# A change to a kernel

A Trainium2 kernel in raw Bass. Each change is traced through the code before it is run; then its result is given, and at the end why.

## The inputs

From the reference program:

~~~python
D_MODEL = 1024
BATCH = 1
SEQ = 512
DEPTH = 1
DEC_BATCH = 8
DEC_SEQ = 8
PAST_LEN = 4096
PAGE_SIZE = 128
MIX_WIDTH = D_MODEL
SGU_WIDTH = MIX_WIDTH // 2
CONV_WIDTH = MIX_WIDTH - SGU_WIDTH
SGU_HEADS = 4
SGU_HEAD_DIM = SGU_WIDTH // SGU_HEADS
CHUNK = 128
CONV_K = 31
MEM_TOKENS = 256
X_HEADS = 4
X_HEAD_DIM = D_MODEL // X_HEADS
FFN_DIM = 4 * D_MODEL
IN_COLS = 2 * SGU_WIDTH + 2 * CONV_WIDTH
EPS = 1e-6
kernel_name = 'hymba_sgu_conformer_macaron_decoder_step'
_drawn_inputs = setup_inputs
def setup_inputs(seed: int = 0) -> dict:
    key = jax.random.key(seed)
    ks = iter(jax.random.split(key, 48))
    def nrm(shape, scale):
        return jax.random.normal(next(ks), shape, jnp.float32) * scale
    def gain(shape):
        return 1.0 + nrm(shape, 0.02)
    L = DEPTH
    d = D_MODEL
    return {
        'x_prompt': nrm((BATCH, SEQ, d), 1.0),
        'x_sample': nrm((DEC_BATCH, DEC_SEQ, d), 1.0),
        'mem_prompt': nrm((BATCH, MEM_TOKENS, d), 1.0),
        'cache_mem_k': nrm((L, DEC_BATCH, MEM_TOKENS, X_HEADS, X_HEAD_DIM), 1.0),
        'cache_mem_v': nrm((L, DEC_BATCH, MEM_TOKENS, X_HEADS, X_HEAD_DIM), 1.0),
        'state_conv': nrm((L, DEC_BATCH, CONV_K - 1, CONV_WIDTH), 0.5),
        'ffn1_g_pre': gain((L, d)),
        'ffn1_w_gate': nrm((L, d, FFN_DIM), d ** -0.5),
        'ffn1_w_up': nrm((L, d, FFN_DIM), d ** -0.5),
        'ffn1_w_down': nrm((L, FFN_DIM, d), FFN_DIM ** -0.5),
        'ffn1_g_post': gain((L, d)),
        'mix_g_pre': gain((L, d)),
        'mix_w_in': nrm((L, d, IN_COLS), d ** -0.5),
        'sgu_ln_g': gain((L, SGU_WIDTH)),
        'sgu_ln_b': nrm((L, SGU_WIDTH), 0.02),
        'sgu_w_s': nrm((L, SGU_HEADS, CHUNK, CHUNK), CHUNK ** -0.5),
        'sgu_b_s': 1.0 + nrm((L, SGU_HEADS, CHUNK), 0.02),
        'conv_w': nrm((L, CONV_K, CONV_WIDTH), CONV_K ** -0.5),
        'conv_b': nrm((L, CONV_WIDTH), 0.02),
        'conv_ln_g': gain((L, CONV_WIDTH)),
        'conv_ln_b': nrm((L, CONV_WIDTH), 0.02),
        'mix_w_out': nrm((L, MIX_WIDTH, d), MIX_WIDTH ** -0.5),
        'mix_g_post': gain((L, d)),
        'mem_g': gain((L, d)),
        'xattn_g_pre': gain((L, d)),
        'xattn_w_q': nrm((L, d, X_HEADS * X_HEAD_DIM), d ** -0.5),
        'xattn_w_k': nrm((L, d, X_HEADS * X_HEAD_DIM), d ** -0.5),
        'xattn_w_v': nrm((L, d, X_HEADS * X_HEAD_DIM), d ** -0.5),
        'xattn_w_o': nrm((L, X_HEADS * X_HEAD_DIM, d), (X_HEADS * X_HEAD_DIM) ** -0.5),
        'xattn_g_post': gain((L, d)),
        'ffn2_g_pre': gain((L, d)),
        'ffn2_w_gate': nrm((L, d, FFN_DIM), d ** -0.5),
        'ffn2_w_up': nrm((L, d, FFN_DIM), d ** -0.5),
        'ffn2_w_down': nrm((L, FFN_DIM, d), FFN_DIM ** -0.5),
        'ffn2_g_post': gain((L, d)),
    }
def setup_inputs(seed=0):
    import zlib
    import numpy as np
    out = dict(_drawn_inputs(seed))
    spreads = {}
    factors = {'ffn1_g_pre': 3.885,
     'ffn1_g_post': 5.909,
     'sgu_ln_g': 8.091,
     'sgu_ln_b': 8.57,
     'sgu_b_s': 4.702,
     'conv_b': 4.197,
     'conv_ln_g': 7.084,
     'conv_ln_b': 8.0,
     'mix_g_post': 4.064,
     'mem_g': 2.911,
     'xattn_g_pre': 4.992,
     'xattn_g_post': 18.973,
     'ffn2_g_pre': 28.985,
     'ffn2_g_post': 47.087}
    for name, (base, spread) in spreads.items():
        noise = np.random.default_rng([zlib.crc32(name.encode()), seed]).standard_normal(out[name].shape)
        drawn = base * np.exp(spread * noise) if base else spread * noise
        out[name] = __import__('jax').numpy.asarray(drawn.astype(out[name].dtype))
    for name, factor in factors.items():
        out[name] = (out[name] * factor).astype(out[name].dtype)
    return out
~~~

## The kernel

This version passes the check below. Parts that the changes do not touch are left out, as marked.

~~~python
from contextlib import ExitStack
import concourse.bass as bass
from concourse import mybir
F32 = mybir.dt.float32
F32R = mybir.dt.float32r
ACT = mybir.ActivationFunctionType
ALU = mybir.AluOpType
AX_X = mybir.AxisListType.X
ds = bass.ds
PARTS = 2
PDT = F32R
PRODUCTS = [(0, 0), (0, 1), (1, 0)]
P = 128
D = 1024
KT = D // P
FFN = 4096
SEQ = 512
NB = 8
DEC = 8
T = SEQ + NB * DEC
# ... lines 21 to 23 left out
MEM = 256
MT = MEM // P
# ... lines 26 to 29 left out
TAPS = 31
LEFT = TAPS - 1
GLU_S = LEFT + SEQ
GLU_W = GLU_S + NB * (LEFT + DEC)
EPS = 1e-6
TT = 5
# ... lines 36 to 43 left out
class Plan:
# ... lines 45 to 48 left out
        self.base = {}
    def job_run(self, name, count):
        self.base[name] = (self.jobs, self.n)
        self.jobs += count
        self.n += count
    def use(self, *names):
        for name in names:
            self.aux[name] = (len(self.aux), self.n)
            self.n += 1
def make_plan():
    pl = Plan()
    pl.use("x0", "x1", "gains", "x2", "x3", "x4", "convw", "spatial", "pre1")
    pl.job_run("ffn1", BLOCKS * JOBS_PER_BLOCK)
    pl.use("post1", "pre2")
    pl.job_run("glu0", 4)
    pl.use("state0", "state1", "mem0", "mem1")
    pl.job_run("glu1", 4)
    pl.use("rcol")
# ... lines 67 to 69 left out
    pl.use("vt0")
    pl.job_run("k2", 2)
    pl.job_run("sv2", 1)
    pl.use("vt1")
    pl.job_run("sv3", 1)
    pl.use("vt2")
    pl.job_run("u0", 1)
    pl.use("vt3")
    pl.job_run("u1", 1)
    pl.job_run("u2", 1)
    pl.job_run("u3", 1)
    pl.job_run("k4", 4)
# ... lines 82 to 90 stand in the diff
        for b in (2 * i, 2 * i + 1):
            pl.use(f"kta{b}", f"ktb{b}")
            if b:
                pl.use(f"ss{b - 1}")
        if i:
            pl.use(f"pt{i - 1}")
    pl.use("pt3", "ss7", "pv0", "pv1", "pv2", "sprob", *[f"pv{o}" for o in range(3, 8)], "pvs", "pvt")
# ... lines 98 to 105 stand in the diff
    pl = make_plan()
    y_prompt, y_sample, mem_k_o, mem_v_o, cs_p, cs_s, cv_p, cv_s = out
    w2 = {n: a[n].rearrange("l r c -> (l r) c") for n in (
# ... lines 109 to 115 left out
    with ctx:
        def sb(name, shape, dt=F32):
            return ctx.enter_context(nc.sbuf_tensor(name, shape, dt))
        def views(name, *tiles):
            size = 0
            found = {}
            for group in tiles:
                used = 0
                with ExitStack() as inner:
                    for n, shape, dt in group:
                        found[n] = inner.enter_context(nc.sbuf_tensor(n, shape, dt))
                        words = 1
                        for s in shape[1:]:
                            words *= s
                        used += words
                size = max(size, used)
            sb(name, [P, size])
            return found
# ... lines 134 to 152 left out
        h = sb("h", [P, KT, T])
        raw = sb("raw", [P, RAW, KT, 256])
        rr = views("region_r", [("R", [P, T], F32), ("acc", [P, T], F32)], [("part", [P, 4, HALF], F32)])
        rw = views("region_w", [("wp", [P, 2, PARTS, KT, P], PDT), ("kT", [P, KT, MEM], F32), ("vtok", [P, MT, D], F32)],
                   [("wu", [P, 7, PARTS, KH, P], PDT), ("q13", [P, 2, KH, P], F32)],
                   [("wp_", [P, 2, PARTS, KT, P], PDT), ("b12", [P, PARTS, KH, HALF], PDT)],
                   [("wpv", [P, 2, PARTS, KT, P], PDT), ("v5", [P, MT, D], F32)],
                   [("wp__", [P, 2, PARTS, KT, P], PDT), ("kT_", [P, KT, MEM], F32), ("memT", [P, KT, MEM], F32)],
                   [("wpx", [P, 2, PARTS, KT, P], PDT), ("mix_x", [P, PARTS, KT, P], PDT)],
                   [("w8", [P, 8, KT, P], PDT)])
        R, acc, part = (rr[k] for k in ("R", "acc", "part"))
        wp, kT, vtok, wu, q13, b12, memT, v5 = (rw[k] for k in ("wp", "kT", "vtok", "wu", "q13", "b12", "memT", "v5"))
        above = PARTS * KT * T
# ... lines 166 to 172 stand in the diff
                   [("a1", [P, above], F32), ("sv", [P, TT, SGW], F32), ("glu", [P, CT, GLU_W], F32)],
# ... lines 174 to 180 stand in the diff
                    ("taps1", [P, NB, DEC, TAPS], F32), ("spare1", [P, 8 * T - 2 * SGW - 2 * CW - TAPS * NB * DEC], F32)])
        rf = views("region_f", [("f", [P, KT, T], F32)],
                   [("ps", [P, MT, 2, HEADS, 4 * 40], F32)],
# ... lines 184 to 190 stand in the diff
        f, ps, wsr, graw, cwraw = (rf[k] for k in ("f", "ps", "wsr", "graw", "cwraw"))
        xin, memraw, sv, glu, kring, ytok = (ra[k] for k in ("xin", "memraw", "sv", "glu", "kring", "ytok"))
        sq, sil, psm, os_ = (rt[k] for k in ("sq", "sil", "psm", "os"))
# ... lines 194 to 198 left out
        memjunk = sil[:, :, :].rearrange("p a b -> p (a b)")[:, 0:D]
# ... lines 200 to 205 left out
        t1, t2, k1, k2 = slice(0, HALF), slice(HALF, T), slice(KH, KT), slice(0, KH)
        B11, B12, B21, B22 = f[:, k1, t1], f[:, k1, t2], f[:, k2, t1], f[:, k2, t2]
        ROOTS = {"plain": (1.0, 0), "half": (4.0, 1), "query": (float(D // HEADS), 2)}
        GAINS = ["ffn1_g_pre", "ffn1_g_post", "mix_g_pre", "mix_g_post", "mem_g", "xattn_g_pre",
# ... lines 210 to 213 left out
        NORMED = {"ffn1": ra["ffn_x"], "glu0": rw["mix_x"], "q": ra["q_x"], "ffn2": ra["ffn_x"]}
# ... lines 215 to 256 left out
        gate_out, gate_scaled, k_stored, v_stored = (sem(x) for x in ("gate_out", "gate_scaled", "k_stored", "v_stored"))
# ... lines 258 to 274 left out
        sums["cvar"] = {x: sem(f"cvar_{x}") for x in ("squared", "recip", "summed")}
# ... lines 276 to 292 left out
        stored, y_stored = sem("stored"), sem("y_stored")
# ... lines 294 to 335 left out
        between = (mix_in[0:4] + keys[0:1] + mix_in[4:5] + keys[1:2] + mix_in[5:8] + keys[2:4]
# ... lines 337 to 384 left out
        def _(sp):
# ... lines 386 to 452 left out
            sp.wait_ge(y_stored, 16 * TT)
            sp.wait_ge(stored, 16 * 5)
            sp.wait_ge(k_stored, 16)
            sp.wait_ge(v_stored, 16)
        @block.gpsimd
        def _(pool):
            nc.gpsimd.memset(epst[:, 1:2], 4.0 * EPS).then_inc(eps_set, 1)
            nc.gpsimd.memset(epst[:, 2:3], EPS * (D // HEADS)).then_inc(eps_set, 1)
# ... lines 461 to 466 left out
            for row, rows, src in VECTORS[6:]:
                pool.dma_start(graw[row:row + rows, :], src).then_inc(ld_rest, 16)
# ... lines 469 to 498 left out
            pool.dma_start(lnb[:, :], a["sgu_ln_b"].partition_broadcast(P).rearrange("p l c -> p (l c)")).then_inc(ld_ln, 16)
            pool.dma_start(cs_s[0, :, 0:LEFT - DEC, :], a["state_conv"][0, :, DEC:LEFT, :]).then_inc(stored, 16)
# ... lines 501 to 507 stand in the diff
            wait_freed(pool, "glu")
            pool.dma_start(cs_p[0, 0, :, :], osm[64:64 + LEFT, :]).then_inc(stored, 16)
            pool.dma_start(cs_s[0, :, LEFT - DEC:LEFT, :], osm[0:NB * DEC, :]).then_inc(stored, 16)
            pool.wait_ge(stored, 16 * 5)
            pool.wait_ge(job_done, pl.base["out"][0] + 8)
# ... lines 513 to 518 stand in the diff
                else:
                    wait_aux(pool, f"ktb{b - 4}")
                dst = kring[:, b % 4] if b % 4 < 3 else k3[:, :, :]
                pool.dma_start(dst, ck[b].rearrange("(t p) d -> p t d", p=P)).then_inc(ld_k[b % 4], 16)
            for b in (0, 1, 5, 2, 3, 4):
                if b < 3:
                    wait_aux(pool, f"ktb{4 + b}")
                elif b == 5:
# ... lines 527 to 534 left out
        def _(act):
            def prepare(J, b=0, products=None):
                if isinstance(b, int):
                    J, b = J + JOBS_PER_BLOCK * b, 0
                if is_kv(J) or J >= pl.jobs:
                    return
                s = J // 2
                act.wait_ge(loaded[s % RAW], 16 * (s // RAW + 1) + b * 16 * SLABS_PER_BLOCK // RAW)
                if products:
                    act.wait_ge(*products)
                elif last_user(J) is not None:
                    act.wait_ge(job_done, last_user(J) + 1 + b * JOBS_PER_BLOCK)
                nc.scalar.activation(weights(J)[:, 0], raw[:, s % RAW, :, (J % 2) * P:(J % 2 + 1) * P], ACT.Copy)\
                    .then_inc(whi, 1)
            def copy_job(name, i, dst, cols=None):
# ... lines 550 to 556 left out
                free(nc.scalar.activation(dst if cols else halves(dst), src, ACT.Copy), u)
# ... lines 558 to 562 left out
            def root(name, n_features, kind="plain", beside=None):
                k, col = ROOTS[kind]
# ... lines 565 to 569 left out
                if name != "cvar":
                    root_spread(name)
            def root_spread(name):
                act.wait_ge(spread, NORMS.index(name) + 1)
                if name.startswith("post"):
                    act.wait_ge(*normed_to(name, "scaled", 1))
                elif name in ("pre1", "pre4"):
                    act.wait_ge(normed, 1 if name == "pre1" else KT + 1)
                nc.scalar.activation(R[:, 0:HALF], spread_of(name, 0), ACT.Copy)
                free_aux(nc.scalar.activation(R[:, HALF:T], spread_of(name, 1), ACT.Copy), name)
            def warm(func):
# ... lines 581 to 587 stand in the diff
                    elif t in (1, 3, 5):
                        prepare(t // 2)
                    nc.scalar.activation(dst[:, 0, t], h[:, t], ACT.Copy, scale=gain[g][t]).then_inc(sums[pre]["hi"], 1)
# ... lines 591 to 596 stand in the diff
                prepare(pl.base[job][0] + 4)
            def gates(name, i, func, ahead=False):
                J, u = pl.base[name][0] + i, pl.base[name][1] + i
                for e in range(2):
                    if not ahead:
# ... lines 602 to 604 left out
            def ffn(name, post, beside=None):
                J0, u0 = pl.base[name]
                def b_high(dst, src):
                    nc.scalar.activation(dst, src, ACT.Copy).then_inc(b_hi, 1)
                def high(tile, src):
                    nc.scalar.activation(mid[:, 0, tile], src, ACT.Copy).then_inc(mid_hi, 1)
                def first_pair():
                    act.wait_ge(normed, KT * STAGE[name] + KH)
                    b_high(nb[:, P2, 0], B21)
                    b_high(nb[:, P3, 0], B22)
                    act.wait_ge(normed, KT * (STAGE[name] + 1))
                    b_high(nb[:, P1, 0], B11)
# ... lines 617 to 684 left out
                def first_group(g, b):
# ... lines 686 to 689 left out
                    third_tile()
                    act.wait_ge(job_done, J0 + 8)
                    high_q2(g, b)
# ... lines 693 to 700 stand in the diff
                    high_a11(g, b)
                    high_q13(g, b)
# ... lines 703 to 708 left out
                def groups(g0, b):
                    for g in range(g0, GROUPS):
                        last, after_up = g == GROUPS - 1, g % 2 == 0 and g > g0
# ... lines 712 to 716 left out
                        elif after_up:
# ... lines 718 to 752 left out
                def fourth_tile():
                    wait_use_freed(act, u0 + 7)
                    high(3, sil[:, 1])
# ... lines 756 to 782 left out
            for row, rows, src in VECTORS[:6]:
                act.dma_start(graw[row:row + rows, :], src).then_inc(ld_small, 16)
# ... lines 785 to 802 left out
            def memory_roots():
# ... lines 804 to 808 left out
                act.wait_ge(mem_sq, MT)
                nc.scalar.activation(mss, mss, ACT.Sqrt, scale=1.0 / D, bias=epst[:, 0:1]).then_inc(mem_rt, 1)
# ... lines 811 to 814 left out
            for r in range(2):
# ... lines 816 to 818 left out
                for ct in range(CT):
                    dst = glu[:, ct, GLU_S + 38 * 4 * r:GLU_S + 38 * 4 * (r + 1)].rearrange("p (b k) -> p b k", b=4)[:, :, 0:LEFT]
# ... lines 821 to 882 left out
            act.wait_ge(sv_mv, TT)
# ... lines 884 to 892 left out
            for t in range(CT):
# ... lines 894 to 897 left out
                if t >= 2:
                    act.wait_ge(*normed_to("cvar", "summed", t - 1))
                nc.scalar.activation(sq[:, t % 2], f[:, 4 + t], ACT.Square).then_inc(sums["cvar"]["squared"], 1)
            for t in range(4):
                if t == 1:
                    root("cvar", CW)
                act.wait_ge(gated, t + 1)
                nc.scalar.activation(mid[:, 0, t], sil[:, t % 2], ACT.Copy).then_inc(mid_hi, 1)
            root_spread("cvar")
# ... lines 907 to 909 left out
            for t in range(CT):
                act.wait_ge(act_b, t + 1)
                nc.scalar.activation(mid[:, 0, 4 + t], f[:, 4 + t], ACT.Copy).then_inc(mid_hi, 1)
            for t in range(2):
                copy_job("v4", t, vT[:, 4 + t], MEM)
            for t in range(2, 4):
                copy_job("v4", t, vT[:, 4 + t], MEM)
            def rows_turned(name, rows):
# ... lines 918 to 924 stand in the diff
                    J, u = pl.base[job][0] + t, pl.base[job][1] + t
                    if t < KT - 1:
                        prepare(J + 2)
                    act.wait_ge(job_done, J + 1)
                    square(post, t, slot(u)[:, :, 0:HALF])
                    if t == 0:
                        warm(ACT.Sqrt)
# ... lines 932 to 938 stand in the diff
                    if beside:
# ... lines 940 to 947 stand in the diff
                if t >= 3:
                    prepare(pl.base["q"][0] + t + 2)
                wait_use_freed(act, pl.base["q"][1] + t)
                nc.scalar.activation(qs[:, t].rearrange("p g (b c) -> p g b c", b=4)[:, :, :, 0:DEC],
                                     f[:, t, SEQ:T].rearrange("p (g b k) -> p g b k", g=2, b=4), ACT.Copy).then_inc(qs_ready, 1)
            def keys_turned(b):
                wait_aux(act, f"kta{b}")
                free_aux(nc.scalar.activation(kts[:, b % 2, :, 0:P], eight(aux(f"kta{b}")), ACT.Copy), f"kta{b}")
# ... lines 956 to 961 stand in the diff
                for hd in range(HEADS):
                    if hd % 2 == 0:
                        act.wait_ge(mx_ready, 2 * i + hd // 2 + 1)
                    ins = nc.scalar.activation(prob[:, i % 2, hd], aux(f"sc{i}")[:, hd // 2, (hd % 2) * MEM:(hd % 2 + 1) * MEM],
# ... lines 966 to 975 left out
            def out_high(o):
                wait_aux(act, f"pv{o}")
                ins = nc.scalar.activation(mid[:, 0, o, 0:SEQ], aux(f"pv{o}")[:, 0, :], ACT.Copy)
# ... lines 979 to 996 left out
            nc.scalar.activation(os_[:, 0], aux("pvs")[:, 0, 0:MEM], ACT.Copy).then_inc(os_ready, 1)
# ... lines 998 to 1005 left out
            wait_aux(act, "post4")
# ... lines 1007 to 1014 left out
        def _(dve):
            V = nc.vector
            def prepare(J, b=0):
                if isinstance(b, int):
                    J, b = J + JOBS_PER_BLOCK * b, 0
                if is_kv(J) or J >= pl.jobs:
                    return
                s = J // 2
                dve.wait_ge(whi, prepared(J) + 1 + b * KT)
                V.tensor_tensor(weights(J)[:, 1], raw[:, s % RAW, :, (J % 2) * P:(J % 2 + 1) * P],
                                weights(J)[:, 0].bitcast(F32), ALU.subtract).then_inc(wlo, 1)
# ... lines 1026 to 1036 left out
            def low_part(pre, g, t, dst=n):
                dve.wait_ge(*normed_to(pre, "hi", t + 1))
                V.scalar_tensor_tensor(out=dst[:, 1, t], in0=h[:, t], scalar=gain[g][t], in1=dst[:, 0, t].bitcast(F32),
                                       op0=ALU.mult, op1=ALU.subtract).then_inc(sums[pre]["ready"], 1)
            def post_norm(post, g, pre=None, gpre=None, dst=n, behind=None):
# ... lines 1042 to 1044 left out
                dve.wait_ge(spread, NORMS.index(post) + 1)
                def scaled(t):
                    dst, by = (f[:, t], R[:, :]) if t else (halves(f[:, t]), spread_over(post))
                    V.scalar_tensor_tensor(out=dst, in0=dst, scalar=gain[g][t], in1=by,
                                           op0=ALU.mult, op1=ALU.mult).then_inc(sums[post]["scaled"], 1)
                def added(t):
                    dve.wait_ge(*normed_to(post, "scaled", t + 1))
                    V.tensor_tensor(h[:, t], h[:, t], f[:, t], ALU.add).then_inc(sums[post]["done"], 1)
# ... lines 1053 to 1057 left out
                wait_freed(dve, post)
# ... lines 1059 to 1069 left out
            def pre_sum(pre, job):
                reciprocal(pre)
                prepare(pl.base[job][0] + 3)
                if pre in ("pre1", "pre4"):
                    dve.wait_ge(spread, NORMS.index(pre) + 1)
                else:
                    wait_freed(dve, pre)
# ... lines 1077 to 1082 left out
            def ffn(name, post, g_pre, beside=None):
                J0, u0 = pl.base[name]
                def b_low(k, dst, src):
                    dve.wait_ge(b_hi, 8 * STAGE[name] + k + 1)
                    V.tensor_tensor(dst[:, 1], src, dst[:, 0].bitcast(F32), ALU.subtract).then_inc(b_lo, 1)
                def low(tile, src):
                    dve.wait_ge(mid_hi, HI0[name] + tile + 1)
                    V.tensor_tensor(mid[:, 1, tile], src, mid[:, 0, tile].bitcast(F32), ALU.subtract).then_inc(mid_ready, 1)
# ... lines 1091 to 1093 left out
                def first_pair():
# ... lines 1095 to 1097 left out
                    pre = "pre1" if name == "ffn1" else "pre4"
                    V.scalar_tensor_tensor(out=halves(f[:, 0]), in0=halves(h[:, 0]), scalar=gain[g_pre][0], in1=spread_over(pre),
                                           op0=ALU.mult, op1=ALU.mult).then_inc(normed, 1)
                    wait_freed(dve, pre)
# ... lines 1102 to 1144 left out
                def sum_q13(g, b):
                    s = slab_in(g, b)
                    if not (name == "ffn1" and g == 4 and isinstance(b, int) and b == 0):
                        dve.wait_ge(q2_sum, group_count(name, g - 1, b))
                        dve.wait_ge(q13_lo, group_count(name, g - 1, b))
                    V.tensor_tensor(q13[:, :, :, :], a22_and_a11(s), a21_twice(s), ALU.add).then_inc(q13_sum, 1)
                def low_a11(g, b):
                    dve.wait_ge(a11_hi, group_count(name, g, b))
                    V.tensor_tensor(wu[:, P1, 1], a11_of(group_slab(name, g)), wu[:, P1, 0].bitcast(F32), ALU.subtract)\
                        .then_inc(a11_lo, 1)
# ... lines 1155 to 1203 left out
                def lows(g, b):
                    for e in range(2):
                        tile = g - 1 + e
                        dve.wait_ge(mid_hi, HI0[name] + tile + 1 + b * KT)
                        V.tensor_tensor(mid[:, 1, tile], up_c[:, e], mid[:, 0, tile].bitcast(F32), ALU.subtract)\
                            .then_inc(mid_ready, 1)
                def first_group(g, b):
                    sum_q13(g, b)
                    wait_use_freed(dve, u0 + 4)
                    multiply(6, 0)
                    low_a11(g, b)
# ... lines 1215 to 1217 left out
                    dve.wait_ge(q13_hi, group_count(name, g, b))
                    V.tensor_tensor(wu[:, P7, 1], q13[:, 1], wu[:, P7, 0].bitcast(F32), ALU.subtract).then_inc(q13_lo, 1)
# ... lines 1220 to 1231 stand in the diff
                    seventh()
                    low_a11(g, b)
# ... lines 1234 to 1237 left out
                    low_a11(g + 1, b)
                    low_q4(g, b)
                def groups(g0, b):
                    for g in range(g0, GROUPS):
# ... lines 1242 to 1248 stand in the diff
                        if after_up:
                            multiply_c22(g - 1, b)
# ... lines 1251 to 1267 left out
                        if g + 2 < GROUPS:
                            low_a11(g + 2, b)
# ... lines 1270 to 1337 left out
            def glu_value(g, e):
# ... lines 1339 to 1346 left out
                dst = glu[:, ct, GLU_S:GLU_W].rearrange("p (b k) -> p b k", b=NB)[:, :, LEFT:LEFT + DEC]
# ... lines 1348 to 1353 left out
            def conv(pair, beside):
                for e in range(2):
                    wait_use_freed(dve, pl.base[f"glu{pair}"][1] + 2 + e)
                for k in range(TAPS):
                    for step in beside.get(k, ()):
                        step()
                    done = 2 * (pair * TAPS + k)
                    for e in range(2):
                        ct = 2 * pair + e
                        w = convw[:, ct, k:k + 1]
                        dst, src = f[:, 4 + ct, 0:SEQ], glu[:, ct, k:k + SEQ]
                        if k == 0:
                            V.tensor_scalar(dst, src, w, convb[ct], ALU.mult, ALU.add).then_inc(conv_step, 1)
# ... lines 1367 to 1369 left out
                        else:
                            dve.wait_ge(conv_step, done - 2 + e + 1)
# ... lines 1372 to 1433 left out
            def gated_low(t):
                dve.wait_ge(mid_hi, HI0["mix"] + t + 1)
                V.tensor_tensor(mid[:, 1, t], sil[:, t % 2], mid[:, 0, t].bitcast(F32), ALU.subtract).then_inc(mid_ready, 1)
            dve.wait_ge(ld_bs, 16)
            for t in range(4):
# ... lines 1439 to 1444 left out
                free_aux(V.tensor_tensor(s[:, SEQ:T].rearrange("p (b i) -> p b i", b=NB),
# ... lines 1446 to 1451 left out
                if t == 2:
                    reciprocal("cvar")
            gated_low(3)
# ... lines 1455 to 1466 stand in the diff
                        prepare(pl.base[job][0] + t + 2)
                    add_square(post, t)
                    if t == KT - 2:
                        prepare(pl.base[job][0] + KT + 1)
            project("out", "post2")
            post_norm("post2", "mix_g_post", "pre3", "xattn_g_pre", behind="q")
            pre_sum("pre3", "q")
# ... lines 1474 to 1478 left out
            def keys_turned(b):
                wait_aux(dve, f"ktb{b}")
                free_aux(V.tensor_copy(kts[:, b % 2, :, P:2 * P], eight(aux(f"ktb{b}"))), f"ktb{b}")
            def sample_scores(b):
                wait_aux(dve, f"ss{b}")
                got, sums_of = aux(f"ss{b}")[:, 0, 0:MEM], psm[:, b // 4]
# ... lines 1485 to 1541 left out
            wait_freed(dve, "post4")
# ... lines 1543 to 1545 left out
            for i in range(TT):
# ... lines 1547 to 1552 left out
        def _(pe):
            def job_products(J, u, X, kt):
                for k, (wi, xi) in enumerate(PRODUCTS):
                    for half in range(2):
                        ins = pe.matmul(slot(u)[:, half, 0:HALF], weights(J)[:, wi, kt], X(xi, kt, half),
                                        start=kt == 0 and k == 0, stop=kt == KT - 1 and k == len(PRODUCTS) - 1)
                if kt == KT - 1:
# ... lines 1560 to 1565 left out
            def job(name, i, X, need=None, b=0):
                J, u = start_job(name, i, b)
                for kt in range(KT):
# ... lines 1569 to 1575 stand in the diff
                    wait_slot(pe, u)
                    pe.wait_ge(loaded[s % RAW], 16 * (s // RAW + 1))
# ... lines 1578 to 1583 stand in the diff
            def jobs(name, X, need=None, count=KT, **kw):
                for i in range(count):
                    job(name, i, X, need if i == 0 else None, **kw)
            def turn(name, tiles):
                wait_slot(pe, pl.aux[name][1])
                for dst, src in tiles:
                    m = src.shape[0]
                    ins = pe.transpose(dst, src, ident[0:m, 0:m])
# ... lines 1592 to 1597 left out
            def spread_out(name):
                pe.wait_ge(*normed_to(name, "recip", 1))
                for j in range(4):
                    ins = pe.matmul(spread_of(name, j // 2)[:, j % 2 * FOLD:(j % 2 + 1) * FOLD],
                                    ident[:, j * 32:j * 32 + 1].to_broadcast([P, P]), folded[:, :], start=True, stop=True)
                ins.then_inc(spread, 1)
            def sum_tile(name, t, count, src):
# ... lines 1605 to 1616 left out
            def sum_squares(name, first=None, second=None):
# ... lines 1618 to 1626 left out
                spread_out(name)
# ... lines 1628 to 1633 left out
            def jobs_normed(name, pre, count, src=n, order=ABREAST):
                J, u = pl.base[name]
                def part(i, t):
                    if t == 0:
                        wait_slot(pe, u + i)
# ... lines 1639 to 1645 stand in the diff
                    pe.wait_ge(*normed_to(pre, "ready", t + 1))
                    for i, tile in along[t]:
                        part(i, tile)
                    pe.wait_ge(*normed_to(pre, "squared", t + 1))
                    sum_tile(pre, t, KT, square_of(t))
                for i, t in left[:3]:
                    part(i, t)
                spread_out(pre)
                for i, t in left[3:]:
                    part(i, t)
                for i in range(3, count):
                    job(name, i, half_of(src))
            def ffn(name, pre):
                J0, u0 = pl.base[name]
                def operand(xi, kt, half):
                    k = kt % KH
                    if kt >= KH:
                        return b12[:, xi, k] if half else nb[:, P1, xi, k]
                    return nb[:, P3, xi, k] if half else nb[:, P2, xi, k]
                def product(p, dst, start, marks):
                    for kt in range(KH):
                        for k, (wi, xi) in enumerate(PRODUCTS):
                            ins = pe.matmul(dst[:, 0:HALF], wu[:, p, wi, kt], nb[:, p, xi, kt],
                                            start=start and kt == 0 and k == 0,
                                            stop=kt == KH - 1 and k == len(PRODUCTS) - 1,
# ... lines 1671 to 1713 left out
                def block_of(g0, b):
                    def down_part(J, u, tiles):
                        for kt in tiles:
                            pe.wait_ge(mid_ready, MID0[name] + kt + 1 + b * KT)
# ... lines 1718 to 1745 left out
                def operand_ready(kt):
                    if kt in (0, KH):
                        pe.wait_ge(b_lo, 8 * STAGE[name] + (4 if kt else 2))
# ... lines 1749 to 1804 left out
            memory_jobs("k4", 4)
            def spatial(heads):
                pe.wait_ge(sv_b, TT)
# ... lines 1808 to 1816 left out
            memory_jobs("v0", 4)
# ... lines 1818 to 1826 left out
            spatial((0, 1))
            for t in range(CT):
# ... lines 1829 to 1840 stand in the diff
                    wait_use_freed(pe, pl.base["v4"][1] + e)
# ... lines 1842 to 1847 stand in the diff
            def sample_scores(b):
                name = f"ss{b}"
# ... lines 1850 to 1853 left out
                rows = slice(b % 4 * 32, b % 4 * 32 + 32)
                for d in range(2):
                    for hd in range(HEADS):
                        ins = pe.matmul(aux(name)[hd * 32:(hd + 1) * 32, 0, 0:MEM], qs[:, 2 * hd + d, b // 4, rows],
                                        kts[:, b % 2, 2 * hd + d, :], start=d == 0, stop=d == 1)
                ins.then_inc(filled, 1)
            def turn_probs(i):
                pe.wait_ge(p_ready, 4 * i + 4)
                turn(f"pt{i}", [(eight(aux(f"pt{i}"))[:, 2 * hd + t, :], prob[:, i % 2, hd, t * P:(t + 1) * P])
                                for hd in range(HEADS) for t in range(MT)])
            for i in range(4):
                name = f"sc{i}"
                wait_slot(pe, pl.aux[name][1])
                for hd in range(HEADS):
                    if i == 0 and hd == HEADS - 1:
                        wait_use_freed(pe, pl.base["q"][1] + KT - 1)
                    for d in range(2):
                        ins = pe.matmul(aux(name)[:, hd // 2, (hd % 2) * MEM:(hd % 2 + 1) * MEM],
                                        f[:, 2 * hd + d, i * P:(i + 1) * P], kT[:, 2 * hd + d, :], start=d == 0, stop=d == 1)
# ... lines 1873 to 1902 left out
            for b in range(NB):
                pe.wait_ge(*values_in[b])
                vals = values[b]
                rows = slice(b % 4 * 32, b % 4 * 32 + 32)
# ... lines 1907 to 1916 left out
            def half_job(J, u, half):
                for kt in range(KT):
                    if half == 0:
                        wait_freed(pe, f"pv{kt}")
# ... lines 1921 to 1932 left out
            for i in range(2, KT):
                job("o", i, half_of(mid))
            sum_squares("post3")
            ffn("ffn2", "pre4")
            def rows_of_h(i):
                o, m = token_tile(i)
                turn(f"yh{i}", [(flat(aux(f"yh{i}"))[0:m, kt * P:(kt + 1) * P], h[:, kt, o:o + m]) for kt in range(KT)])
            def rows_of_f(i):
                o, m = token_tile(i)
                if i == 0:
                    pe.wait_ge(y_gained, KT)
                turn(f"yf{i}", [(flat(aux(f"yf{i}"))[0:m, kt * P:(kt + 1) * P], (f[:, kt] if kt < KT - 1 else sil[:, 0])[:, o:o + m])
                                for kt in range(KT)])
            def sum_rows():
                for i in range(TT):
                    o, m = token_tile(i)
                    for src in (acc, sq[:, (KT - 1) % 2]):
                        ins = pe.matmul(aux("post4")[0:m, 0, i:i + 1], src[:, o:o + m], ones[:, 0:1],
# ... lines 1951 to 1964 stand in the diff
        "ffn1_g_pre", "ffn1_w_gate", "ffn1_w_up", "ffn1_w_down", "ffn1_g_post",
        "mix_g_pre", "mix_w_in", "sgu_ln_g", "sgu_ln_b", "sgu_w_s", "sgu_b_s",
        "conv_w", "conv_b", "conv_ln_g", "conv_ln_b", "mix_w_out", "mix_g_post",
        "mem_g", "xattn_g_pre", "xattn_w_q", "xattn_w_k", "xattn_w_v", "xattn_w_o", "xattn_g_post",
# ... lines 1969 to 1971 left out
def kernel(**inputs):
# ... lines 1973 to 1978 left out
    for name in _INS:
        x = _np.ascontiguousarray(inputs[name])
        arrays[f"in_{name}_dram"] = x
        aps[name] = nc.dram_tensor(f"in_{name}_dram", x.shape, _mybir.dt.from_np(x.dtype), kind="ExternalInput").ap()
    outs = [nc.dram_tensor(f"out_{i}_dram", shape, _mybir.dt.float32, kind="ExternalOutput").ap()
# ... lines 1984 to 1987 left out
~~~

## The check

Each version is built for the chip and then run in the instruction-level simulator with its race detector on. The run must end, and the outputs must be finite and agree with the reference within bounds. A version can fail by a data race, a semaphore race, a deadlock, NaN or inf, wrong values, a read of memory that it has not written, or a refusal by the build. The simulator fills memory that was never written with NaN and refuses most reads of bytes that still belong to an earlier tile.

## Change 1, to the kernel above

~~~diff
--- before.py
+++ after.py
@@ -82,9 +82,8 @@
     pl.job_run("v0", 4)
     pl.use("cmean", "glu", "sg0", "sg1", "cvar", "sg2", "sg3")
     pl.job_run("v4", 4)
-    pl.use("ktok0", "ktok1")
     pl.job_run("out", 8)
-    pl.use("vtok0", "post2", "vtok1", "pre3")
+    pl.use("vtok0", "post2", "vtok1", "ktok0", "ktok1", "pre3")
     pl.job_run("q", 8)
     for i in range(4):
         pl.use(f"sc{i}")
@@ -98,8 +97,8 @@
     pl.job_run("o", 8)
     pl.use("post3", "pre4")
     pl.job_run("ffn2", BLOCKS * JOBS_PER_BLOCK)
-    pl.use("yh0", "yh1", "post4", "yf0", "yf1")
-    for i in range(2, TT):
+    pl.use("yh0", "post4", "yf0")
+    for i in range(1, TT):
         pl.use(f"yh{i}", f"yf{i}")
     return pl
 def build(nc, a, out):
@@ -166,7 +165,7 @@
         ra = views("region_a", [("nb", [P, 7, PARTS, KH, HALF], PDT)], [("n", [P, PARTS, KT, T], PDT)],
                    [("pT", [P, 8, SEQ], F32), ("kts", [P, 2, KT, MEM], F32)],
                    [("pT_", [P, 8, SEQ], F32), ("vx", [P, 2, MT, D], F32)],
-                   [("vT", [P, KT, MEM], F32), ("ktok", [P, MT, D], F32)],
+                   [("vT", [P, KT, MEM], F32)],
                    [("xb", [P, 5 * PARTS * KH * HALF], PDT), ("ffn_x", [P, PARTS, KT, P], PDT)],
                    [("xc", [P, above], PDT), ("q_x", [P, PARTS, KT, P], PDT)],
                    [("a0", [P, above], F32), ("xin", [P, TT, D], F32)],
@@ -174,7 +173,7 @@
                    [("a2", [P, above], F32), ("memraw", [P, MT, D], F32)],
                    [("a3", [P, above], F32), ("kring", [P, 3, MT, D], F32)],
                    [("a4", [P, above], F32), ("ytok", [P, TT, D], F32)])
-        rm = views("region_mid", [("mid", [P, PARTS, KT, T], PDT)],
+        rm = views("region_mid", [("mid", [P, PARTS, KT, T], PDT)], [("ktok", [P, MT, D], F32)],
                    [("prob", [P, 2, HEADS, MEM], F32), ("k3", [P, MT, D], F32), ("qs", [P, KT, 2, 4 * 40], F32)],
                    [("taps0", [P, NB, DEC, TAPS], F32), ("spare0", [P, 4 * T - TAPS * NB * DEC], F32),
                     ("lng", [P, SGW], F32), ("lnb", [P, SGW], F32), ("straw", [120, 2, CW], F32),
@@ -184,7 +183,8 @@
                    [("wsr", [P, 4, P], F32), ("graw", [84, P], F32), ("cwraw", [TAPS, CW], F32)])
         rt = views("region_t", [("sq", [P, 2, T], F32), ("sil", [P, 2, T], F32)],
                    [("psm", [P, 2, MEM], F32), ("os", [P, 2, MEM], F32)])
-        nb, n, pT, kts, vx, vT, ktok = (ra[k] for k in ("nb", "n", "pT", "kts", "vx", "vT", "ktok"))
+        nb, n, pT, kts, vx, vT = (ra[k] for k in ("nb", "n", "pT", "kts", "vx", "vT"))
+        ktok = rm["ktok"]
         mid, prob, k3, qs = rm["mid"], rm["prob"], rm["k3"], rm["qs"]
         lng, lnb, straw = rm["lng"], rm["lnb"], rm["straw"]
         taps = (rm["taps0"], rm["taps1"])
@@ -501,7 +501,7 @@
             pool.wait_ge(sv_b, TT)
             pool.dma_start(cv_p[0, 0, :, :], sv[:, 3]).then_inc(stored, 16)
             pool.dma_start(cv_s.rearrange("l b s c -> (l b s) c"), sv[0:NB * DEC, 4]).then_inc(stored, 16)
-            for name, dst, rows, done in (("ktok", mem_k_o, ktok, k_stored), ("vtok", mem_v_o, vtok, v_stored)):
+            def store_rows(name, dst, rows, done):
                 for t in range(MT):
                     wait_freed(pool, f"{name}{t}")
                 pool.dma_start(dst.rearrange("l b (t p) h d -> p (l b t) (h d)", p=P), rows[:, :, :]).then_inc(done, 16)
@@ -513,6 +513,8 @@
             nc.gpsimd.memset(qs[:, :, :, :], 0.0).then_inc(qs_zero, 1)
             for b in (1, 2, 3, 0, 4, 5, 6, 7):
                 if b == 0:
+                    store_rows("vtok", mem_v_o, vtok, v_stored)
+                    store_rows("ktok", mem_k_o, ktok, k_stored)
                     pool.wait_ge(job_done, pl.base["q"][0] + 5)
                 elif b < 4:
                     pool.wait_ge(job_done, pl.base["out"][0] + 8)
@@ -581,7 +583,7 @@
                 i = warmed[0] = warmed[0] + 1
                 nc.scalar.activation(small[:, 90 + i:91 + i], epst[:, 0:1], func)
             warmed = [0]
-            def pre_norm(post, pre, g, job, kind="plain", dst=n, ahead=None):
+            def pre_norm(post, pre, g, job, kind="plain", dst=n, ahead=None, behind_first=None):
                 for t in range(KT):
                     if post:
                         act.wait_ge(*normed_to(post, "done", t + 1))
@@ -591,6 +593,8 @@
                     if t >= 4:
                         act.wait_ge(*normed_to(pre, "summed", t - 3))
                     nc.scalar.activation(square_of(t), h[:, t], ACT.Square).then_inc(sums[pre]["squared"], 1)
+                    if t == 0 and behind_first:
+                        behind_first()
                 if ahead:
                     ahead()
                 root(pre, D, kind, lambda: prepare(pl.base[job][0] + 3))
@@ -693,8 +697,8 @@
                     nc.scalar.activation(wu[:, P7, 0], q13[:, 1], ACT.Copy).then_inc(q13_hi, 1)
                     copy_p1(g, b)
                     high_a2(g, b)
+                    fourth_tile()
                     high_a11(g + 1, b)
-                    fourth_tile()
                     high_q4(g, b)
                 def start_groups(g, b, sixth, seventh):
                     act.wait_ge(job_done, sixth)
@@ -918,7 +922,6 @@
                 for t in range(MT):
                     wait_aux(act, f"{name}{t}")
                     free_aux(nc.scalar.activation(rows[:, t], flat(aux(f"{name}{t}")), ACT.Copy), f"{name}{t}")
-            rows_turned("ktok", ktok)
             def project(job, post, beside=None):
                 behind = pl.base[job][0] + KT
                 for t in range(KT):
@@ -932,7 +935,7 @@
                     free(nc.scalar.activation(halves(f[:, t]), slot(u)[:, :, 0:HALF], ACT.Copy), u)
                     if t == KT - 2:
                         if job == "out":
-                            act.wait_ge(stored, 16 * 3)
+                            act.wait_ge(stored, 16 * 5)
                         prepare(behind + 1)
                 def before_spread():
                     prepare(behind + 2)
@@ -940,8 +943,7 @@
                         beside()
                 root(post, D, beside=before_spread)
             project("out", "post2", lambda: rows_turned("vtok", vtok))
-            act.wait_ge(k_stored, 16)
-            pre_norm("post2", "pre3", "xattn_g_pre", "q", "query")
+            pre_norm("post2", "pre3", "xattn_g_pre", "q", "query", behind_first=lambda: rows_turned("ktok", ktok))
             warm(ACT.Exp)
             act.wait_ge(qs_zero, 1)
             for t in range(KT):
@@ -956,6 +958,7 @@
             def probs_turned(i):
                 wait_aux(act, f"pt{i}")
                 free_aux(nc.scalar.activation(pT[:, :, i * P:(i + 1) * P], eight(aux(f"pt{i}")), ACT.Copy), f"pt{i}")
+            act.wait_ge(k_stored, 16)
             for i in range(4):
                 if i >= 2:
                     wait_aux(act, f"pt{i - 2}")
@@ -1220,12 +1223,11 @@
                     wait_use_freed(dve, u0 + 5)
                     multiply(7, 1)
                     low_a2(g, b)
-                    low_a11(g + 1, b)
-                    sum_q13(g + 1, b)
                     wait_use_freed(dve, u0 + 6)
                     low(2, sil[:, 0])
                     wait_use_freed(dve, u0 + 7)
                     low(3, sil[:, 1])
+                    low_a11(g + 1, b)
                     low_q4(g, b)
                 def start_groups(g, b, seventh, eighth):
                     sum_q13(g, b)
@@ -1242,7 +1244,7 @@
                         last, after_up = g == GROUPS - 1, g % 2 == 0 and g > g0
                         if last:
                             prepare(J0 + 16, b)
-                        elif g > 4 or g0 < 4:
+                        else:
                             sum_q13(g + 1, b)
                         if after_up:
                             multiply_first(g - 1, b)
@@ -1455,12 +1457,12 @@
             wait_freed(dve, "cvar")
             for t in range(CT):
                 V.tensor_tensor(f[:, 4 + t], f[:, 4 + t], R[:, :], ALU.mult).then_inc(cn_ready, 1)
-            for t in range(2):
-                prepare(pl.base["out"][0] + t)
             for t in range(CT):
                 dve.wait_ge(mid_hi, HI0["mix"] + 4 + t + 1)
                 V.tensor_tensor(mid[:, 1, 4 + t], f[:, 4 + t], mid[:, 0, 4 + t].bitcast(F32), ALU.subtract)\
                     .then_inc(mid_ready, 1)
+            for t in range(2):
+                prepare(pl.base["out"][0] + t)
             def project(job, post):
                 for t in range(KT):
                     if t < KT - 1:
@@ -1569,7 +1571,7 @@
                     if need:
                         need(kt)
                     job_products(J, u, X, kt)
-            def memory_jobs(name, count):
+            def memory_jobs(name, count, between=None):
                 for i in range(count):
                     J, u = pl.base[name][0] + i, pl.base[name][1] + i
                     s = J // 2
@@ -1578,6 +1580,8 @@
                     for kt in range(KT):
                         ins = pe.matmul(slot(u)[:, 0, 0:MEM], raw[:, s % RAW, kt, (J % 2) * P:(J % 2 + 1) * P], memT[:, kt, :],
                                         start=kt == 0, stop=kt == KT - 1)
+                        if between and i == 0 and kt == 4:
+                            between()
                     ins.then_inc(job_done, 1)
             def half_of(tile):
                 return lambda part, kt, half: tile[:, part, kt, half * HALF:(half + 1) * HALF]
@@ -1639,7 +1643,7 @@
                         pe.wait_ge(wlo, prepared(J + i) + 1)
                     job_products(J + i, u + i, half_of(src), t)
                 wait_slot(pe, u)
-                for i in range(16):
+                for i in range(0 if pre == "pre3" else 16):
                     pe.matmul(slot(u)[:, 0, 0:P], ident[:, :], ident[:, :], start=True, stop=True)
                 along, left = order
                 for t in range(KT):
@@ -1829,12 +1833,9 @@
                 pe.wait_ge(*normed_to("cvar", "squared", t + 1))
                 sum_tile("cvar", t, CT, sq[:, t % 2])
             spatial((2, 3))
-            spread_out("cvar")
-            memory_jobs("v4", 4)
+            memory_jobs("v4", 4, lambda: spread_out("cvar"))
             def turn_row(name, src, t):
                 turn(f"{name}{t}", [(eight(aux(f"{name}{t}"))[:, ft, :], src[:, ft, t * P:(t + 1) * P]) for ft in range(KT)])
-            for t in range(MT):
-                turn_row("ktok", kT, t)
             jobs("out", half_of(mid), lambda kt: pe.wait_ge(mid_ready, MID0["mix"] + kt + 1))
             def first_rows():
                 for e in range(2):
@@ -1842,6 +1843,8 @@
                     wait_use_freed(pe, pl.base["v4"][1] + 2 + e)
                 turn_row("vtok", vT, 0)
             sum_squares("post2", first_rows, lambda: turn_row("vtok", vT, 1))
+            for t in range(MT):
+                turn_row("ktok", kT, t)
             jobs_normed("q", "pre3", KT)
             for e in range(3):
                 wait_use_freed(pe, pl.base["q"][1] + 4 + e)
@@ -1951,14 +1954,12 @@
                                         start=src is acc, stop=src is not acc)
                 return ins
             rows_of_h(0)
-            rows_of_h(1)
             wait_slot(pe, pl.aux["post4"][1])
             pe.wait_ge(*normed_to("post4", "added", KT - 2))
             pe.wait_ge(*normed_to("post4", "squared", KT))
             sum_rows().then_inc(filled, 1)
             rows_of_f(0)
-            rows_of_f(1)
-            for i in range(2, TT):
+            for i in range(1, TT):
                 rows_of_h(i)
                 rows_of_f(i)
 _INS = ["x_prompt", "x_sample", "mem_prompt", "cache_mem_k", "cache_mem_v", "state_conv",
~~~

### Trace

1. Inventory, in diff order.
- Plan: `ktok0`, `ktok1` move from before `out` to after `vtok1`. The tail becomes `yh0, post4, yf0, yh1, yf1, ...`.
- Views: `ktok` [P,2,1024] F32 leaves region_a for region_mid, and the name is rebound through `rm`.
- Pool: the store loop becomes `store_rows`, called at `b == 0`, vtok first.
- ACT: `behind_first` hook in `pre_norm`; `fourth_tile()` ahead of `high_a11(g + 1, b)`; ktok copy moved; `stored` wait 48 to 80; `k_stored` wait moved before the score loop.
- DVE: `sum_q13(g + 1, b)` moves from `first_group` into `groups`; `low_a11(g + 1, b)` goes after `low(3, ...)`; two `out` prepares go after the mid lows.
- PE: `between` hook in `memory_jobs` carrying the cvar spread; dummy matmuls removed for pre3; ktok turns moved; tail order changed.

2. Does PE still issue uses in plan order? After `jobs("out")` comes `sum_squares("post2", first_rows, ...)`, whose callbacks turn vtok0 and vtok1. Then come the ktok0 and ktok1 turns and `jobs_normed("q", "pre3", KT)`. The plan has `vtok0, post2, vtok1, ktok0, ktok1, pre3`, then q. Aux numbers and use numbers come from `use`, and both orders agree. Job numbers do not move, because `use` never changes `jobs`.

3. How far back can a use reach? The slot helper lines are left out. With two banks per slot (`slot(u)[:, half]`) and eight banks, four slots fit. On that count ktok0 reuses out7, ktok1 reuses vtok0, pre3 reuses post2, q0 reuses vtok1, q1 reuses ktok0 and q2 reuses ktok1. ACT frees out7 in `project`, vtok0/1 in the beside callback, and post2 in `root_spread`. It frees ktok0/1 in `behind_first`, after the t=0 square. The PE turns for ktok do not wait on that square, so q1 and q2 wait only for copies whose inputs are already being produced. There is no cycle.

4. ACT around t=0 of pre3: the high part waits `normed_to(post, "done", 1)`, then the square, then `wait_aux(act, "ktok0")`. DVE's post_norm needs the post2 spread, which PE issues before the ktok turns. PE then waits for pre3 ready 1, produced by DVE from ACT's first high part, already issued. It closes without needing ktok.

5. Bytes of new `ktok`. Region_mid words: mid is 2·8·576 = 9216, and ktok is 0..2047. In the prob group, prob is 2·4·256 = 2048 (0..2047), k3 is 2048..4095, and qs is 4096..6655. So ktok overlaps mid's high part and prob only. The region size stays 9216. Pool's `memset(qs)` and the b=3 load into k3, both possibly before the ktok store, touch neither ktok word range.

6. Can ACT write ktok while mid is still read? `project("out")` waits `job_done, J + 1` for t=7 before this point, so every out product has completed. DVE's reads of the high part fed `mid_ready`, on which those products waited. The sources of the `stored` DMAs, perhaps `osm`, are covered by `act.wait_ge(stored, 16 * 5)` at t=6. All five `stored` DMAs are printed (one cs_s, cv_p, cv_s, cs_p, second cs_s), so 80 is the exact total and no partial count can satisfy it.

7. Does that larger wait hang? Formerly Pool sat on vtok's free before the last two state stores. With `def store_rows`, it goes straight to `wait_freed(pool, "glu")`. Glu's use precedes v4 and out in the plan, so its release does not need ACT past t=6. Leaving the store loop in place would have been a cycle; moving it breaks that.

8. Store of ktok against prob. Pool at `b == 0` waits for both ktok frees and issues the DMA with `k_stored` +16. ACT waits `act.wait_ge(k_stored, 16)` before the four-score loop whose activation writes `prob`. Pool reaches b=0 after b=1,2,3, whose printed wait is `job_done` out+8. Its memset waits only for stored 80 and out+8. ACT's `qs_zero` wait is met before Pool reaches the store. Nothing Pool awaits before this store is behind ACT's k_stored wait.

9. The deleted early `k_stored` wait protected n's words 2048.. in region_a; ktok is no longer there. vT occupies words 0..2047 of region_a, and pre_norm writes n there. ACT has already waited for aux vtok0 and vtok1, so PE's reads of vT are complete.

10. Is kT still intact for the late turn? It sits at region_w words 4096..6143 and the scores read it later as `kT[:, 2 * hd + d, :]`, so it must survive anyway. vtok is 6144..8191, disjoint. vtok's store is issued later than before, and ffn2 rewrites those words. Only `sp.wait_ge(v_stored, 16)` is printed. However, Pool issues it before the ktok DMA and the b=0 load, well ahead of ffn2.

11. cvar spread in the middle of v4 job 0: uses run cvar, sg2, sg3, v4_0. The spread writes cvar's slot while v4_0 accumulates in another slot, so `start=True` clears a different bank. The PSUM page of the Trainium skill limits that clearing to the output's 2 KiB bank. v4_1 is four after cvar and waits for its free, but the spread is issued at i=0, kt=4, before that wait. Recip comes from DVE at gated t=2, after ACT's root at t=1; sg2 and sg3 are already issued. No loop forms.

12. DVE prepares for out 0 and 1 now follow four lows. ACT's highs come from act_b and do not wait for `wlo` in the printed lines. PE out job 0 waits for both; order of `wlo` increments is unchanged.

13. FFN first group, g=4: ACT's fourth tile waits use u0+7, released by DVE work before `low_a11(5)` in either order. DVE `low(3)` waits `mid_hi`, supplied by that tile without a11. Then low_a11(5) waits for high_a11(5), and low_q4 for high_q4: same sequence on both engines.
sum_q13(5) once ran in `first_group`, with the loop skipping g=4 when g0=4. Now g=4 runs it once. g=5 gives sum 6, g=6 gives 7, and g=7 takes the `last` branch if GROUPS is 8. For g0<4 the old condition was always true. Counts are equal, and its q13_lo wait refers to group 4's low, already issued.

14. Dummy matmuls for pre3: `range(0)` emits none. Real products start with `start=True` at kt=0, k=0, so nothing read the dummies' result. `wait_slot(pe, u)` stays.

15. Tail: PE issues yh0, post4, yf0, yh1, yf1, matching the plan. yf1 is four after yh0, yh2 four after post4. Would an engine demand yh1 before post4? PE would then be stuck if that engine's part of post4's `added` or `squared` counts came later, since post4 now precedes yh1. The ACT and DVE copies of those rows are in omitted lines. Printed are `wait_aux(act, "post4")` and DVE's `wait_freed(dve, "post4")` before `for i in range(TT)`, which fits an index-by-index consumer. This stays open but has no printed fault.

16. Weighing: no printed line yields a fault. The riskiest new access is ACT's ktok copy into mid's words and the later prob overwrite. The first is closed by `job_done` of out 7, the second by the moved `act.wait_ge(k_stored, 16)`. The residual risk is the tail's unseen consumers, where a deadlock would be the failure. The forecast is a pass.

Verdict before the run: it passes the check (chance of passing: 83 in 100).

### Result

The version passed the check. It also gave the right result on a Trainium2 chip.

## Why change 1 passed

A near version failed with a semaphore race:

~~~text
SemaphoreRace: Activation (I-1823) waits for semaphore $228 stored >= 48, which can be met by Pool (I-478) (incremented it to 16), Pool (I-480) (incremented it to 32), Pool (I-481) (incremented it to 48) and also by Pool (I-481) (incremented it to 48), Pool (I-483) (incremented it to 64), Pool (I-484) (incremented it to 80): on hardware the wait may pass after either.
~~~

From that version to this one:

~~~diff
--- before.py
+++ after.py
@@ -936,5 +936,5 @@
                     if t == KT - 2:
                         if job == "out":
-                            act.wait_ge(stored, 16 * 3)
+                            act.wait_ge(stored, 16 * 5)
                         prepare(behind + 1)
                 def before_spread():
~~~

The easiest place to break is the `stored` wait. Before the change, Pool issued three `stored` DMAs and then sat in the store loop on vtok's release. ACT gives that release only in the callback after `project`'s t = 6 wait. The last two `stored` DMAs could therefore not be issued before ACT passed `16 * 3`, so 48 could mean only the first three.

The change takes that loop out of the way as `store_rows`, called at `b == 0`. Pool now needs only `wait_freed(pool, "glu")`, so all five DMAs may be in flight. The near version keeps 48, and its message lists both I-478, I-480, I-481 and I-481, I-483, I-484 as ways to meet it. I-483 and I-484 are likely the two stores after the glu wait.

This version waits `16 * 5`. Exactly five DMAs increment `stored`, and `sp.wait_ge(stored, 16 * 5)` uses the same total, so 80 is reached only when all have landed. The rule is in the message, and the Trainium skill's DMA page agrees: DMAs in flight on one semaphore can fill each other's partial counts.

The moved loop also keeps the wait for 80 from deadlocking. With it in its old place, ACT would await stores that stood behind vtok's release (not run).

The trace in hindsight. Steps 6 and 7 decided it: five increments of 16 make 80, and moving the loop removes the cycle. One statement is false: step 5 says that `ktok` overlaps mid's high part and prob only, but its words 0..2047 also cover `taps0` (words 0..1983) and the start of `spare0` in the same region. That does not change the verdict: `mid` had already been written over those words, and step 6 has every out product complete. Step 6 justifies 80 as a total, but does not say why 48 had been safe earlier, namely Pool's wait on vtok, which step 7 mentions only for the cycle. Its "perhaps `osm`" is a guess about which bytes the wait guards. Step 3's four-slot reuse and step 15's consumers of the output rows rest on left-out lines, and step 10 names no wait that guards vtok's words before ffn2. The pass settles steps 3 and 15 for deadlock, and the simulator's race detector found nothing at step 10. The right result on a chip agrees but does not prove an order there.

To carry over. When a blocking wait is moved out from between DMAs that share one semaphore, recheck every wait for a partial count on it: such a count is sound only while the later DMAs cannot be issued until the waiter has passed or the counted DMAs have completed.
